# A change to a kernel

A Trainium2 kernel in raw Bass. Each change is traced through the code before it is run; then its result is given, and at the end why.

## The inputs

From the reference program:

~~~python
D_MODEL = 1024
BATCH = 1
SEQ = 256
DEPTH = 2
N_MIXERS = 4
GRID_W = 64
CONV_K = 5
NORM_EPS = 1e-6
GDN_HEADS = 8
GDN_DK = 128
GDN_DV = 128
GDN_CHUNK = 64
GDN_QK = GDN_HEADS * GDN_DK
GDN_V = GDN_HEADS * GDN_DV
GDN_CONV_CH = 2 * GDN_QK + GDN_V
GDN_IN = GDN_CONV_CH + GDN_V + 4 * GDN_HEADS
SSD_INNER = 2 * D_MODEL
SSD_HEADDIM = 64
SSD_HEADS = SSD_INNER // SSD_HEADDIM
SSD_GROUPS = 4
SSD_STATE = 128
SSD_CHUNK = 64
SSD_BC = SSD_GROUPS * SSD_STATE
SSD_CONV_CH = SSD_INNER + 2 * SSD_BC
SSD_IN = SSD_INNER + SSD_CONV_CH + 2 * SSD_HEADS
SWA_HEADS = 16
SWA_KV_HEADS = 4
SWA_HEADDIM = 64
SWA_WINDOW = 128
SWA_IN = (SWA_HEADS + 2 * SWA_KV_HEADS) * SWA_HEADDIM
SWA_OUT = SWA_HEADS * SWA_HEADDIM
ROPE_THETA = 10000.0
NA_HEADS = 16
NA_HEADDIM = 64
NA_ROWS = 8
NA_COLS = 16
NA_WIDTH = NA_HEADS * NA_HEADDIM
NA_IN = 3 * NA_WIDTH
PEER_HEADS = 8
PEER_NKEYS = 128
PEER_EXPERTS = PEER_NKEYS * PEER_NKEYS
PEER_QDIM = 256
PEER_HALF = PEER_QDIM // 2
PEER_TOPK = 16
~~~

The reference program's inputs, by name, type and shape:

~~~text
x: float32 [1, 256, 1024]
norm_mix: float32 [2, 1024]
norm_ffn: float32 [2, 1024]
norm_final: float32 [1024]
gdn_w_in: float32 [1, 1024, 4128]
gdn_conv: float32 [1, 5, 3072]
gdn_a_log: float32 [1, 2, 8]
gdn_dt_bias: float32 [1, 2, 8]
gdn_norm: float32 [1, 128]
gdn_w_out: float32 [1, 1024, 1024]
ssd_w_in: float32 [1, 1024, 5184]
ssd_conv: float32 [1, 5, 3072]
ssd_conv_b: float32 [1, 3072]
ssd_a_log: float32 [1, 2, 32]
ssd_dt_bias: float32 [1, 2, 32]
ssd_d: float32 [1, 32]
ssd_norm: float32 [1, 2048]
ssd_w_out: float32 [1, 2048, 1024]
swa_w_in: float32 [0, 1024, 1536]
swa_sink: float32 [0, 16]
swa_w_out: float32 [0, 1024, 1024]
na_w_in: float32 [0, 1024, 3072]
na_rpb: float32 [0, 16, 15, 31]
na_w_out: float32 [0, 1024, 1024]
peer_w_q: float32 [2, 1024, 2048]
peer_keys: float32 [2, 8, 2, 128, 128]
peer_u: float32 [2, 16384, 1024]
peer_v: float32 [2, 16384, 1024]
~~~

## The kernel

This version passes the check below. Parts that the changes do not touch are left out, as marked.

~~~python
from contextlib import ExitStack
import numpy as np
import concourse.bass as bass
from concourse import mybir
F32 = mybir.dt.float32
F32R = mybir.dt.float32r
U32 = mybir.dt.uint32
ALU = mybir.AluOpType
ACT = mybir.ActivationFunctionType
AX = mybir.AxisListType
P = 128
D = 1024
KD = D // P
T = 256
NT = T // P
EPS = 1e-6
TAPS = 5
GH = 8
GC = 3 * GH
GSYS = 2 * GH * NT
GB = GSYS // 4
LEVELS = 7
SH = 32
SP_ = 64
SG = 4
SR = SH // SG
SI = SH * SP_
SX = SI // P
SC = SX + 2 * SG
PH = 8
HP = 2 * PH
TOPK = 16
# ... lines 33 to 35 left out
EARLY = 48
def host_constants():
    j, i = np.arange(P)[:, None], np.arange(P)[None, :]
    rows = [j == i, j <= i, j >= i, j < i, j > i, np.ones((P, P)), np.broadcast_to(i, (P, P))]
    levels = []
# ... lines 41 to 46 left out
C_EYE, C_UPI, C_LOI, C_UPS, C_LOS, C_ONE, C_IOTA, C_ALL = range(8)
# ... lines 48 to 65 left out
def hybrid_encoder(nc, a, out):
    order, at, tables = weight_stream(a)
    ctx = ExitStack()
    with ctx:
        def sb(name, shape, dt=F32):
            return ctx.enter_context(nc.sbuf_tensor(name, shape, dt))
        def sem(name):
            return ctx.enter_context(nc.semaphore(name))
        PS = [ctx.enter_context(nc.psum_tensor(f"bank{i}", [P, 512], F32)) for i in range(8)]
        def cutter(tensor, size):
            at_column = [0]
            def take(*shape, dt=None):
                n = int(np.prod(shape))
                v = tensor[:, at_column[0]:at_column[0] + n]
                at_column[0] += n
                assert at_column[0] <= size, at_column
                if dt is not None:
                    v = v.bitcast(dt)
                if len(shape) > 1:
                    names = "abcd"[:len(shape)]
                    v = v.rearrange(f"p ({' '.join(names)}) -> p {' '.join(names)}", **dict(zip(names, shape)))
                return v
            return take
# ... lines 89 to 92 left out
        def flat(v, names):
            return v.rearrange(f"p {names} -> p ({names})")
        x_sb = sb("x_sb", [P, NT, D])
        hT = [sb("hT_" + s, [P, KD, T], F32R) for s in ("hi", "lo")]
        ring = sb("ring", [P, RING, D])
        w_part = [sb("w_" + s, [P, SPLIT, D // 2], F32R) for s in ("hi", "lo")]
        p_ag = [sb("p_ag_" + s, [P, 2, T], F32R) for s in ("hi", "lo")]
# ... lines 100 to 106 stand in the diff
        ident = const[:, C_EYE, :]
        upper = const[:, C_UPI, :]
# ... lines 109 to 121 stand in the diff
        g_gain = take(1, P)
        take = cutter(arena, P * T)
        g_feat = take(GC, T)
        g_tok = take(NT, GC, P)
# ... lines 126 to 129 left out
        g_Y = take(GSYS, P)
        spare = take(2048)
        g_pad = flat(g_Y, "s d")[:, 0:4 * 260].rearrange("p (s w) -> p s w", s=4)
        g_acc = flat(g_Y, "s d")[:, 1040:1040 + 4 * T].rearrange("p (s w) -> p s w", s=4)
        g_E = g_feat[:, 2 * GH:3 * GH, :]
# ... lines 135 to 141 stand in the diff
        g_S = g_Y[:, 16:32, :]
        g_vp = g_AT[:, 0:16, :]
        g_inter = g_AT[:, 16:32, :]
        g_o = g_TT[:, 0:16, :]
        g_sq = g_TT[:, 16:32, :]
        s_conv = tiny(SC, TAPS)
# ... lines 148 to 154 stand in the diff
        s_tok = take(NT, SI)
        s_siluz = take(NT, SI)
        s_y = take(NT, SI)
        s_skip = take(NT, SI)
# ... lines 159 to 165 stand in the diff
        s_gain = arena[:, 25600:25600 + SI]
        take = cutter(arena, P * T)
        take(EARLY * T)
        p_qT = take(HP, T)
        p_s = take(NT, HP, P)
        p_cand = take(NT * PH, TOPK * TOPK)
        p_kT = flat(p_cand, "h k")[:, 0:HP * P].rearrange("p (h k) -> p h k", h=HP)
        p_hot = flat(p_qT, "h t").rearrange("p (h k) -> p h k", h=NT * PH)
        p_top = take(NT, HP, TOPK)
# ... lines 175 to 179 left out
        p_abf = take(2, NT * PH, TOPK)
        p_key = take(2, NT * PH, TOPK)
        p_gate = take(NT * PH, TOPK)
        p_sum, p_rsum = take(NT * PH), take(NT * PH)
# ... lines 184 to 193 stand in the diff
        half_used = sem("half_used")
# ... lines 195 to 212 stand in the diff
            sp.dma_start(x_sb[:, :, :], a["x"]).then_inc(x_loaded, 16)
            def load_unit(n):
# ... lines 215 to 252 left out
        def _(pe):
            def mm(o, w, r, first=True, last=True):
                return pe.matmul(o, w, r, start=first, stop=last)
# ... lines 256 to 289 left out
            def rows_of(n, src, first, last_one, it=0, step=0):
                for hf in range(2):
                    s = half(n, hf, it, step)
                    for t in range(NT):
                        last = part_mm(PS[4 + 2 * t + hf][:, :], lambda p: src(p, t),
                                       lambda p: w_part[p][:, s, :], first, last_one)
                    last.then_inc(half_used, 1)
            def by_channel(name, bank):
# ... lines 298 to 309 stand in the diff
                last.then_inc(SEM["g_gate_ps"], 1)
                def turn_tok(gi):
                    pe.wait_ge(SEM["g_silued"], 2 * gi + 2)
                    if gi == 0:
                        pe.wait_ge(SEM["g_zs"], 4)
                    if gi >= 4:
                        pe.wait_ge(SEM["g_toksb"], gi - 3)
# ... lines 317 to 334 left out
                last.then_inc(SEM["g_cum"], 1)
                turn_tok(11)
                pe.wait_ge(SEM["g_qk"], 2)
                for gi in range(GH):
                    if gi >= 4:
                        pe.wait_ge(SEM["g_backsb"], gi - 3)
                    for e in range(2):
                        for t in range(NT):
# ... lines 343 to 356 stand in the diff
                    if h >= 2:
                        pe.wait_ge(SEM["g_KE"], h - 1)
# ... lines 359 to 362 left out
                    last.then_inc(SEM["g_kq"], 1)
# ... lines 364 to 447 left out
            def ssd():
# ... lines 449 to 487 left out
                mm(PS[2][0:SH, 3 * P:4 * P], s_da[:, 1, r], lower).then_inc(SEM["s_cum"], 1)
                pe.wait_ge(SEM["s_silued"], SC)
                pe.wait_ge(SEM["s_toksb"], SX // 2)
                for g in range(SG):
                    if g >= 2:
                        pe.wait_ge(SEM["s_cb"], g - 1)
                    for st in range(NT):
# ... lines 495 to 509 stand in the diff
                        pe.wait_ge(SEM["s_y"], 2 * (g - 1))
                    pe.wait_ge(SEM["s_m"], h + 1)
                    o = slice(h % SR * SP_, (h % SR + 1) * SP_)
# ... lines 513 to 516 left out
                    mm(PS[b + 1][:, o], s_M[:, h % 2, 1, 0, :], x1, False, True).then_inc(SEM["s_yps"], 1)
# ... lines 518 to 558 left out
                    pe.wait_ge(SEM["p_gelu"], it * tiles + (P * lyr + i - 1))
                columns(PS[i % 2][:, 0:T], n, it, 8)
            def values(lyr, i, n, it=0, tiles=0, first=False, last_one=False):
                pe.wait_ge(SEM["p_ag"], it * tiles + (P * lyr + i + 1))
                rows_of(n, lambda p, t: p_ag[p][:, i % 2, t * P:(t + 1) * P], first, last_one, it, 8)
            def experts(lyr):
# ... lines 565 to 575 left out
                for t in range(NT):
                    last = pe.transpose(PS[7][:, t * P:(t + 1) * P], flat(p_gate[:, t * PH:(t + 1) * PH, :], "h k"), ident)
                last.then_inc(SEM["p_Tps"], 1)
                pe.wait_ge(SEM["p_gelu"], P * lyr + EARLY)
                def tokens16(it, first=False):
# ... lines 581 to 588 stand in the diff
                    tokens16(it)
                n1, n2 = n0 + EARLY, n0 + 2 * EARLY
                for i in range(4):
                    values(lyr, i, n1 + i, first=i == 0)
# ... lines 593 to 596 left out
                pe.wait_ge(SEM["p_mul"], 64 * (lyr + 1))
# ... lines 598 to 600 left out
                with pe.Fori(0, (P - EARLY) // 2 - 1) as it:
                    hidden(lyr, i + 2, n2 + 3, it, 2)
                    values(lyr, i + 1, n2 + 4, it, 2)
# ... lines 604 to 610 stand in the diff
            route(0)
            experts(0)
            turn_h(2)
# ... lines 614 to 618 left out
        def _(dve):
            chain = [0]
            def link(ins):
                chain[0] += 1
                ins.then_inc(dve_chain, 1)
                dve.wait_ge(dve_chain, chain[0])
            def wide(v, n):
                return v.rearrange("p (a o) -> p a o", o=1).to_broadcast([v.shape[0], v.shape[1], n])
            def rows(v, n):
                return v.rearrange("p (o c) -> p o c", o=1).to_broadcast([v.shape[0], n, v.shape[1]])
# ... lines 629 to 639 left out
            def norm(i):
                norm_stats(i)
                for t in range(NT):
                    dve.tensor_scalar(h_tok[:, t, :], x_sb[:, t, :], n_rstd[:, t:t + 1], None, ALU.mult).then_inc(n_h, 1)
                for k in range(KD):
                    if k % 2 == 0:
# ... lines 646 to 651 stand in the diff
                dve.tensor_tensor(hT[1][:, 2 * b:2 * b + 2, :], PS[b][:, :].rearrange("p (e t) -> p e t", e=2),
                                  hT[0][:, 2 * b:2 * b + 2, :].bitcast(F32), ALU.subtract).then_inc(oT_lo, 1)
            def rest_of_unit(n, it=0, step=0):
                for hf in range(2):
                    dve.wait_ge(hi_ready, it * step + (2 * n + hf + 1))
                    s = (2 * n + hf) % SPLIT
                    dve.tensor_tensor(w_part[1][:, s, :], ring[:, n % RING, hf * 512:(hf + 1) * 512],
                                      w_part[0][:, s, :].bitcast(F32), ALU.subtract).then_inc(lo_ready, 1)
# ... lines 660 to 665 left out
            def conv(m, pad, acc, taps, padded, conved, silued):
# ... lines 667 to 671 left out
                for j in range(1, TAPS):
                    ins = dve.scalar_tensor_tensor(o, pad[:, m % 4, j:j + T], taps[:, m, j:j + 1], o, ALU.mult, ALU.add)
# ... lines 674 to 677 left out
            def gdn():
# ... lines 679 to 685 left out
                dve.scalar_tensor_tensor(g_ab, g_mx, -2.0, g_z, ALU.mult, ALU.add).then_inc(SEM["g_gateb"], 1)
                dve.wait_ge(SEM["g_gact"], 1)
                link(dve.tensor_tensor(g_z, g_mx, g_ab, ALU.add))
                dve.scalar_tensor_tensor(g_g, g_z, -1.0, rows(g_nega, NT), ALU.mult, ALU.mult).then_inc(SEM["g_gg"], 1)
                def tok_copy(gi):
                    dve.wait_ge(SEM["g_tokps"], gi + 1)
                    dve.tensor_copy(g_tok[:, :, 2 * gi:2 * gi + 2, :],
                                    PS[4 + gi % 4][:, :].rearrange("p (t e d) -> p t e d", t=NT, e=2)
                                    ).then_inc(SEM["g_toksb"], 1)
                for m in range(GC):
                    conv(m, g_pad, g_acc, g_conv, SEM["g_padded"], SEM["g_conved"], SEM["g_silued"])
                    if m >= 5 and m % 2:
                        tok_copy((m - 5) // 2)
# ... lines 699 to 704 stand in the diff
                dve.tensor_scalar(g_ms, g_ss, 1.0, EPS, ALU.mult, ALU.add).then_inc(SEM["g_mean"], 1)
                dve.wait_ge(SEM["g_root"], 1)
                polish(g_ms, g_root, g_inv, g_new, g_rstd)
                dve.wait_ge(SEM["g_toksb"], 12)
                for t in range(NT):
                    v = g_tok[:, t, 0:2 * GH, :]
                    dve.tensor_tensor(v, v, wide(g_rstd[:, t, :], P), ALU.mult).then_inc(SEM["g_qk"], 1)
                dve.wait_ge(SEM["g_exps"], 2)
# ... lines 713 to 723 left out
                    dve.tensor_tensor(g_E[:, h, :], g_E[:, h, :], flat(tmp, "c d"), ALU.add).then_inc(SEM["g_logE"], 1)
# ... lines 725 to 729 left out
                    dve.scalar_tensor_tensor(QE, b[:, T:2 * T], P ** -0.5, g_E[:, h, :], ALU.mult, ALU.mult).then_inc(SEM["g_KE"], 1)
# ... lines 731 to 744 left out
                for n in range(LEVELS * GB):
                    level, b = divmod(n, GB)
                    Tb, TTb = g_T[:, 4 * b:4 * b + 4, :], g_TT[:, 4 * b:4 * b + 4, :]
                    def bank(i):
# ... lines 749 to 762 left out
                def bank(i):
# ... lines 764 to 805 left out
            def ssd():
# ... lines 807 to 812 left out
                dve.scalar_tensor_tensor(s_ab, s_mx, -2.0, s_z, ALU.mult, ALU.add).then_inc(SEM["s_gateb"], 1)
                dve.wait_ge(SEM["s_gact"], 1)
                link(dve.tensor_tensor(s_dt, s_mx, s_ab, ALU.add))
                dve.scalar_tensor_tensor(s_da, s_dt, -1.0, rows(s_nega, NT), ALU.mult, ALU.mult).then_inc(SEM["s_da"], 1)
                def tok_copy(gi):
                    dve.wait_ge(SEM["s_tokps"], gi + 1)
                    dve.tensor_copy(s_tok[:, :, gi * T:(gi + 1) * T],
                                    PS[4 + gi % 4][:, :].rearrange("p (t w) -> p t w", t=NT)).then_inc(SEM["s_toksb"], 1)
                for m in range(SC):
                    conv(m, s_pad, s_acc, s_conv, SEM["s_padded"], SEM["s_conved"], SEM["s_silued"])
                    if m >= 5 and m % 2 and (m - 5) // 2 < SX // 2:
                        tok_copy((m - 5) // 2)
# ... lines 825 to 830 stand in the diff
                        v = PS[6 + g % 2][:, st * T + st * P:st * T + (st + 1) * P]
                        w = PS[6 + g % 2][:, st * T + (1 - st) * P:st * T + (2 - st) * P]
                        dve.tensor_tensor(s_CB[:, g, st, 0, :], v, upper, ALU.mult)
                        dve.tensor_tensor(s_CB[:, g, st, 1, :], v, lower, ALU.mult)
                        last = dve.tensor_copy(s_CB[:, g, st, 2, :], w)
                    last.then_inc(SEM["s_cb"], 1)
                dve.wait_ge(SEM["s_cb"], SG)
                def decay(h):
                    dve.wait_ge(SEM["s_bc"], h + 1)
                    if h >= 2:
                        dve.wait_ge(SEM["s_mv"], h - 1)
# ... lines 842 to 845 left out
                    last.then_inc(SEM["s_d"], 1)
                def weigh(h):
                    g = h // SR
                    dve.wait_ge(SEM["s_e"], h + 1)
# ... lines 850 to 860 stand in the diff
                        dve.wait_ge(SEM["s_yps"], SR * (g + 1))
                        v = slice(g * 512, (g + 1) * 512)
                        dve.tensor_tensor(s_y[:, lt, v], PS[2 + 2 * (g % 2) + lt][:, :], s_skip[:, lt, v], ALU.add).then_inc(SEM["s_y"], 1)
                dve.wait_ge(SEM["s_skip"], 2)
# ... lines 865 to 873 left out
                dve.tensor_scalar(s_ms, s_ss, 1.0 / 512, EPS, ALU.mult, ALU.add).then_inc(SEM["s_mean"], 1)
# ... lines 875 to 895 left out
            def route(lyr):
# ... lines 897 to 904 left out
                first = halves[:, :, 0, :].rearrange("p h (k o) -> p h k o", o=1)
# ... lines 906 to 923 left out
                for e in range(2):
# ... lines 925 to 928 left out
                    link(dve.tensor_reduce(p_key[:, e], hot, AX.X, ALU.add))
                dve.wait_ge(SEM["p_exd"], lyr + 1)
                link(dve.tensor_reduce(p_sum, p_gate, AX.X, ALU.add))
                link(dve.reciprocal(p_rsum, p_sum))
# ... lines 933 to 945 stand in the diff
                    dve.tensor_tensor(v, PS[q % 4][:, :].rearrange("p (t i) -> p i t", t=4)[:, 0:EARLY, :], v,
# ... lines 947 to 954 stand in the diff
                tokens16(0, True)
                with dve.Fori(1, T // 16) as it:
# ... lines 957 to 959 left out
            def experts(lyr):
# ... lines 961 to 969 left out
                    dve.wait_ge(SEM["p_ag_hi"], it * tiles + (count + 1))
                def early(i, it=0, tiles=0):
                    if tiles or i >= 2:
                        dve.wait_ge(half_used, it * 8 + 2 * (n1 + i - 1))
                    row = flat(p_map[:, bass.ds(it * tiles + i, 1), :], "i t") if tiles else p_map[:, i, :]
                    parts(i, row, it, tiles)
                def late(i, it=0, tiles=0):
                    dve.wait_ge(SEM["p_gelu"], it * tiles + (P * lyr + i + 1))
                    row = flat(p_map[:, bass.ds(it * tiles + i, 1), :], "i t") if tiles else p_map[:, i, :]
                    v = p_act[:, i % 2, :]
                    dve.tensor_tensor(v, v, row, ALU.mult).then_inc(SEM["p_gated"], 1)
                    dve.wait_ge(SEM["p_gated"], it * tiles + ((P - EARLY) * lyr + i - EARLY + 1))
# ... lines 982 to 1023 left out
            for t in range(NT):
                ins = dve.scalar_tensor_tensor(x_sb[:, t, :], x_sb[:, t, :], n_rstd[:, t:t + 1], last_gain, ALU.mult, ALU.mult)
            ins.then_inc(SEM["finished"], 1)
        @block.scalar
        def _(act):
            def copy(o, i, scale=1.0):
                return act.activation(o, i, ACT.Copy, scale=scale)
# ... lines 1031 to 1041 left out
            def norm_squares(i):
                for t in range(NT):
                    act.activation(h_junk, x_sb[:, t, :], ACT.Square, accum_out=n_ss[:, t:t + 1]).then_inc(n_sq, 1)
                    act.wait_ge(n_sq, 2 * i + t + 1)
                act.wait_ge(n_mean, i + 1)
                act.activation(n_root, n_ms, ACT.Sqrt).then_inc(n_rooted, 1)
            def norm(i):
                if i:
# ... lines 1050 to 1060 stand in the diff
                return act.activation(ab, ab, ACT.Ln, bias=1.0)
            def gdn():
                for hf in range(2):
                    for q in range(KD // 2):
                        split(at[("gz", hf, q)] + 2)
# ... lines 1066 to 1071 stand in the diff
                softplus_tail(g_ab, SEM["g_gexp"], 1).then_inc(SEM["g_gact"], 1)
                def silu(m):
                    act.wait_ge(SEM["g_conved"], m + 1)
                    act.activation(g_feat[:, m, :], g_acc[:, m % 4, :], ACT.Silu).then_inc(SEM["g_silued"], 1)
                act.wait_ge(SEM["g_pads"], 1)
                for m in range(GC):
                    split_half(at[("gq", m)] + 2, 0)
                    act.wait_ge(half_used, 2 * (at[("gq", m)] + 1))
                    if m >= 4:
                        act.wait_ge(SEM["g_conved"], m - 3)
                    copy(g_pad[:, m % 4, 2:2 + T], PS[m % 2][:, 0:T]).then_inc(SEM["g_padded"], 1)
# ... lines 1083 to 1105 stand in the diff
                    act.wait_ge(SEM["g_backps"], gi + 1)
                    copy(g_feat[:, 2 * gi:2 * gi + 2, :], PS[4 + gi % 4][:, :].rearrange("p (e t) -> p e t", e=2)).then_inc(SEM["g_backsb"], 1)
                for h in range(GH):
                    act.wait_ge(SEM["g_logE"], h + 1)
                    act.activation(g_E[:, h, :], g_E[:, h, :], ACT.Exp).then_inc(SEM["g_E"], 1)
                for n in range(GB, LEVELS * GB):
                    b = n % GB
                    act.wait_ge(SEM["g_Yps"], n + 1)
                    copy(g_Y[:, 4 * b:4 * b + 4, :], PS[n % 2][:, :].rearrange("p (s d) -> p s d", s=4)).then_inc(SEM["g_Y"], 1)
# ... lines 1115 to 1124 left out
            def ssd():
# ... lines 1126 to 1138 left out
                for m in range(SC):
                    split_half(at[("sx", m)] + 2, 0)
                    act.wait_ge(half_used, 2 * (at[("sx", m)] + 1))
                    if m >= 4:
                        act.wait_ge(SEM["s_conved"], m - 3)
                    copy(s_pad[:, m % 4, 2:2 + T], PS[m % 2][:, 0:T]).then_inc(SEM["s_padded"], 1)
                    split_half(at[("sx", m)] + 2, 1)
                    if m:
# ... lines 1147 to 1153 stand in the diff
                        act.wait_ge(SEM["s_yg"], 2 * g + t + 1)
                        act.activation(s_junk, s_y[:, t, g * 512:(g + 1) * 512], ACT.Square,
                                       accum_out=s_ss[:, t, g:g + 1]).then_inc(SEM["s_ss"], 1)
                        act.wait_ge(SEM["s_ss"], 2 * g + t + 1)
# ... lines 1158 to 1164 stand in the diff
                    v = s_E[:, h % 2, :, 0:2, :].rearrange("p t e d -> p t (e d)")
                    act.activation(v, v, ACT.Exp).then_inc(SEM["s_e"], 1)
                    if h > SR and h % SR == 5:
                        group_squares(h // SR - 1)
                group_squares(SG - 1)
                act.wait_ge(SEM["s_mean"], 1)
                act.activation(s_root, s_ms, ACT.Sqrt).then_inc(SEM["s_root"], 1)
# ... lines 1172 to 1191 left out
            def experts(lyr):
# ... lines 1193 to 1201 left out
                def late(i, n, it=0, tiles=0):
# ... lines 1203 to 1205 left out
                        act.wait_ge(SEM["p_ag"], it * tiles + (P * lyr + i - 1))
                    act.activation(p_act[:, i % 2, :], PS[i % 2][:, 0:T], ACT.Gelu).then_inc(SEM["p_gelu"], 1)
# ... lines 1208 to 1212 left out
                        early(i, it, 4)
                act.wait_ge(SEM["p_ex"], lyr + 1)
# ... lines 1215 to 1227 stand in the diff
                late(i0, n2)
                late(i0 + 1, n2 + 1)
                split(n2 + 4)
# ... lines 1231 to 1234 left out
                late(P - 2, n3 - 5)
                split(n3 - 2)
# ... lines 1237 to 1242 stand in the diff
            gdn()
            norm(1)
# ... lines 1245 to 1254 left out
        def _(pool):
            def rows(v, n):
# ... lines 1257 to 1264 stand in the diff
                     (s_bias, a["ssd_dt_bias"].partition_broadcast(P)), (s_alog, a["ssd_a_log"].partition_broadcast(P)),
                     (s_D, a["ssd_d"].partition_broadcast(P))]
            assert len(loads) == N_SMALL
            for o, i in loads:
                pool.dma_start(o, i).then_inc(small_loaded, 16)
            def rest_of_unit(n, it=0, step=0):
                for hf in range(2):
                    pool.wait_ge(hi_ready, it * step + (2 * n + hf + 1))
                    s = (2 * n + hf) % SPLIT
                    pool.tensor_tensor(w_part[1][:, s, :], ring[:, n % RING, hf * 512:(hf + 1) * 512],
                                       w_part[0][:, s, :].bitcast(F32), ALU.subtract).then_inc(lo_ready, 1)
# ... lines 1276 to 1278 left out
            def early_experts(lyr, start):
                rest_of_units(start, tables[lyr] + 2)
                with pool.Fori(0, EARLY // 4) as it:
                    for q in range(4):
                        rest_of_unit(tables[lyr] + 2 + q, it, 8)
            def load_keys(lyr):
                pool.wait_ge(x_added, 8 * lyr + 4)
                pool.dma_start(p_kT, a["peer_kT"][lyr]).then_inc(keys_loaded, 16)
            rest_of_units(0, at[("go", 2)])
            pool.wait_ge(small_loaded, 16 * N_SMALL)
            pool.wait_ge(SEM["g_zs"], 4)
            for t in range(NT):
                v = g_siluz[:, t, :].rearrange("p (h d) -> p h d", h=GH)
                pool.tensor_tensor(v, v, rows(g_gain[:, 0, :], GH), ALU.mult).then_inc(SEM["g_gz"], 1)
# ... lines 1293 to 1310 left out
                pool.tensor_tensor(g_tok[:, c, 0:GH, :], QE[:, :, c, :], rows(upper, GH), ALU.mult).then_inc(SEM["g_P"], 1)
                pool.tensor_tensor(g_PTb[:, :, c, :], QE[:, :, c, :], rows(lower, GH), ALU.mult).then_inc(SEM["g_P"], 1)
# ... lines 1313 to 1319 left out
            pool.wait_ge(SEM["s_silued"], SC)
            pool.dma_start(s_gain, a["ssd_norm"].partition_broadcast(P)).then_inc(gain_loaded, 16)
            pool.wait_ge(SEM["s_toksb"], SX // 2)
            for t in range(NT):
                v = s_tok[:, t, :].rearrange("p (h d) -> p h d", h=SH)
                pool.tensor_tensor(s_skip[:, t, :].rearrange("p (h d) -> p h d", h=SH), v, wide(s_D, SP_),
# ... lines 1326 to 1331 stand in the diff
                if h > SR and h % SR == 4 or h == SH - 1:
                    g = h // SR - (h != SH - 1)
                    for t in range(NT):
                        pool.wait_ge(SEM["s_y"], 2 * g + t + 1)
                        v = s_y[:, t, g * 512:(g + 1) * 512]
                        pool.tensor_tensor(v, v, s_siluz[:, t, g * 512:(g + 1) * 512], ALU.mult).then_inc(SEM["s_yg"], 1)
# ... lines 1338 to 1340 left out
def layout(i):
# ... lines 1342 to 1352 left out
    masks, levels = host_constants()
# ... lines 1354 to 1362 left out
        "gdn_conv": taps(i["gdn_conv"][0]), "gdn_a_log": c(i["gdn_a_log"][0].reshape(-1)),
# ... lines 1364 to 1386 left out
~~~

## The check

Each version is built for the chip and then run in the instruction-level simulator with its race detector on. The run must end, and the outputs must be finite and agree with the reference within bounds. A version can fail by a data race, a semaphore race, a deadlock, NaN or inf, wrong values, a read of memory that it has not written, or a refusal by the build. The simulator fills memory that was never written with NaN and refuses most reads of bytes that still belong to an earlier tile.

## Change 1, to the kernel above

~~~diff
--- before.py
+++ after.py
@@ -100,7 +100,7 @@
         const = sb("const", [P, C_ALL, P])
         arena = sb("arena", [P, P * T])
         work = sb("work", [P, 1792])
-        small = sb("small", [P, 2048])
+        small = sb("small", [P, 1660])
         h_tok = arena[:, 14336:14336 + NT * D].rearrange("p (t d) -> p t d", t=NT)
         h_junk = arena[:, 18432:18432 + D]
         last_gain = ring[:, 0, :]
@@ -109,13 +109,15 @@
         lower = const[:, C_LOI, :]
         ones = const[:, C_ONE, :]
         iota = const[:, C_IOTA, :]
-        tiny = cutter(small, 2048)
+        tiny = cutter(small, 1660)
         norm_w = tiny(4, KD)
         n_ss, n_ms, n_root, n_inv, n_new, n_rstd = (tiny(NT) for _ in range(6))
-        g_ss, g_ms, g_root, g_inv, g_new, g_rstd = (tiny(NT, 2 * GH) for _ in range(6))
+        g_scratch = tiny(512)
+        g_tiny = cutter(g_scratch, 512)
+        g_ss, g_ms, g_root, g_inv, g_new, g_rstd = (g_tiny(NT, 2 * GH) for _ in range(6))
         g_conv = tiny(GC, TAPS)
         g_bias, g_alog, g_nega = (tiny(2 * GH) for _ in range(3))
-        g_z, g_mx, g_ab, g_g, g_beta, g_gc, g_gt, g_wx, g_eg, g_egq = (tiny(NT, 2 * GH) for _ in range(10))
+        g_z, g_mx, g_ab, g_g, g_beta, g_gc, g_gt, g_wx, g_eg, g_egq = (g_tiny(NT, 2 * GH) for _ in range(10))
         take = cutter(work, 1792)
         levels = take(LEVELS * P).bitcast(mybir.dt.float16).rearrange("p (l d) -> p l d", d=P)
         g_wg = take(KD, 4 * GH)
@@ -135,7 +137,6 @@
         g_tmp = g_Y[:, 0:16, :]
         g_KE = spare[:, 0:512].rearrange("p (s w) -> p s w", s=2)
         g_PTb = spare.rearrange("p (h c d) -> p h c d", h=GH, c=NT)
-        g_row = spare[0:GH, 1024:1536]
         g_mask = g_tok[:, 0, 0:GH, :]
         g_vn = g_T
         g_kS = g_Y[:, 0:16, :]
@@ -148,7 +149,9 @@
         s_cbias = tiny(SC)
         s_wg = work[:, 0:KD * 2 * SH].rearrange("p (k c) -> p k c", k=KD)
         s_bias, s_alog, s_nega, s_D = tiny(2 * SH), tiny(2 * SH), tiny(2 * SH), tiny(SH)
-        s_z, s_mx, s_ab, s_dt, s_da, s_ac, s_nac = (tiny(NT, 2 * SH) for _ in range(7))
+        s_dt, s_da, s_ac, s_nac = (tiny(NT, 2 * SH) for _ in range(4))
+        over_g = cutter(g_scratch, 512)
+        s_z, s_mx, s_ab = (over_g(NT, 2 * SH) for _ in range(3))
         s_ss, s_ms, s_root, s_inv, s_new, s_rstd = (tiny(NT, SG) for _ in range(6))
         take = cutter(arena, P * T)
         s_feat = take(SC, T)
@@ -159,7 +162,6 @@
         s_CB = take(SG, NT, 3, P)
         s_pad = take(4, 260)
         s_acc = take(4, T)
-        s_row = take(2 * T)[0:SH, :]
         s_E = take(2, NT, 3, P)
         s_M = take(2, NT, 3, P)
         s_junk = take(512)
@@ -184,10 +186,15 @@
         p_map = arena[:, :].rearrange("p (i t) -> p i t", i=P)
         take = cutter(work, 1792)
         p_T = take(3, T)
-        p_A = take(4, P)
-        p_B = take(4, P)
+        p_A = take(8, P)
+        p_B = [flat(v[:, :, :], "s t").rearrange("p (s d) -> p s d", s=4) for v in p_ag]
+        p_minus = g_scratch[:, 0:T]
+        p_sq = g_scratch[:, T:2 * T].rearrange("p (s d) -> p s d", s=2)
         p_act = work[:, 0:2 * T].rearrange("p (s t) -> p s t", s=2)
+        row = [flat(p[0:SH, :, :], "s t") for p in p_ag]
+        pick = hT[0][0:SH, 0, 0:SH]
         x_loaded, small_loaded, gain_loaded = sem("x_loaded"), sem("small_loaded"), sem("gain_loaded")
+        const_loaded = sem("const_loaded")
         last_gain_loaded = sem("last_gain_loaded")
         landed = [sem(f"unit_landed{i}") for i in range(RING)]
         hi_ready, lo_ready = sem("hi_ready"), sem("lo_ready")
@@ -195,18 +202,18 @@
         dve_chain = sem("dve_chain")
         n_sq, n_mean, n_rooted, n_h, n_hTps, n_hT = (sem("n_" + s) for s in (
             "squares", "mean", "root", "h", "hT_psum", "hT"))
-        n_hTlo, oT_lo, keys_loaded, s_wg_loaded = sem("n_hT_lo"), sem("oT_lo"), sem("keys_loaded"), sem("s_wg_loaded")
+        row_hi, row_lo, picks, n_hTlo, oT_lo, keys_loaded, s_wg_loaded = sem("row_hi"), sem("row_lo"), sem("picks"), sem("n_hT_lo"), sem("oT_lo"), sem("keys_loaded"), sem("s_wg_loaded")
         x_added = sem("x_added")
         oT_psum, oT_ready, o_ready = sem("oT_psum"), sem("oT_ready"), sem("o_ready")
         SEM = {s: sem(s) for s in (
-            "g_gate_ps g_zs g_pads g_padded g_conved g_silued g_gateb g_gact g_gexp g_gg g_betas g_cum g_cumsb g_exps g_rows "
-            "g_tokps g_toksb g_sqsum g_junk g_mean g_root g_qk g_backps g_backsb g_bc g_dexp g_logE g_E g_kq g_KE g_A g_P g_mask g_Yps g_Y "
+            "g_gate_ps g_zs g_pads g_padded g_conved g_silued g_gateb g_gact g_gexp g_gg g_betas g_cum g_cumsb g_exps "
+            "g_tokps g_toksb g_sqsum g_mean g_root g_qk g_backps g_backsb g_bc g_dexp g_logE g_E g_kq g_KE g_A g_P g_mask g_Yps g_Y "
             "g_Zps g_T g_kS g_U0 g_vn0 g_S1ps g_S1 g_RQ g_v1 g_int g_U1 g_vn1 g_Ops g_O g_osum g_omean g_oroot g_gz "
-            "s_gate_ps s_gateb s_gexp s_pads s_mv s_yg s_zs s_padded s_conved s_silued s_gact s_sp s_da s_cum s_nac s_rowsps s_rows s_tokps s_toksb s_skip "
+            "s_gate_ps s_gateb s_gexp s_pads s_mv s_yg s_zs s_padded s_conved s_silued s_gact s_sp s_da s_cum s_nac s_tokps s_toksb s_skip "
             "s_cbps s_cb s_cbl s_bc s_d s_e s_m s_yps s_y s_ss s_mean s_root "
-            "p_qps p_q p_sps p_s p_top p_ex p_exd p_key p_Tps p_T p_hot p_mapps p_map p_mul p_gelu p_gated p_ag_hi p_ag "
+            "p_qps p_q p_sps p_s p_top p_ex p_exd p_key p_Tps p_Tsb p_hot p_hotS p_hotB p_sq p_mapps p_map p_mul p_gelu p_gated p_ag_hi p_ag "
             "finished stored").split()}
-        N_SMALL = 13
+        N_SMALL = 11
         block = ctx.enter_context(nc.Block())
         @block.sync
         def _(sp):
@@ -298,12 +305,17 @@
                 columns(PS[bank][:, 0:T], at[name])
             def out_row(name, k, tiles):
                 rows_of(at[(name, k)], lambda p, t: hT[p][:, k % KD, t * P:(t + 1) * P], k == 0, k == tiles - 1)
+            def spread_row(bank, h, heads):
+                w = pick[0:heads, h:h + 1].to_broadcast([heads, P])
+                mm(bank[:, :], w, row[0][0:heads, :], True, False)
+                return mm(bank[:, :], w, row[1][0:heads, :], False, True)
             def gate_logits(o, wg, k, t):
                 mm(o, hT[0][:, k, t * P:(t + 1) * P].bitcast(F32), wg[:, k, :], k == 0, False)
                 return mm(o, hT[1][:, k, t * P:(t + 1) * P].bitcast(F32), wg[:, k, :], False, k == KD - 1)
             def gdn():
                 for hf in range(2):
                     by_token(("gz", hf), 4 + 2 * hf)
+                pe.wait_ge(small_loaded, 16 * N_SMALL)
                 for t in range(NT):
                     for k in range(KD):
                         last = gate_logits(PS[2][:, t * 32:(t + 1) * 32], g_wg, k, t)
@@ -343,14 +355,13 @@
                             last = pe.transpose(PS[4 + gi % 4][:, (2 * e + t) * P:(2 * e + t + 1) * P],
                                                 g_tok[:, t, 2 * gi + e, :], ident)
                     last.then_inc(SEM["g_backps"], 1)
-                pe.wait_ge(SEM["g_rows"], 1)
+                pe.wait_ge(picks, 1)
+                pe.wait_ge(row_lo, 1)
                 pe.wait_ge(SEM["g_padded"], GC)
                 for h in range(GH):
                     if h >= 2:
                         pe.wait_ge(SEM["g_dexp"], h - 1)
-                    pick = const[0:GH, C_EYE, h:h + 1].to_broadcast([GH, P])
-                    mm(PS[h % 2][:, 0:T], pick, g_row[:, 0:T])
-                    mm(PS[h % 2][:, T:2 * T], pick, g_row[:, T:2 * T]).then_inc(SEM["g_bc"], 1)
+                    spread_row(PS[h % 2], h, GH).then_inc(SEM["g_bc"], 1)
                     if h == 0:
                         pe.wait_ge(SEM["g_cumsb"], 1)
                         pe.wait_ge(SEM["g_backsb"], GH)
@@ -495,15 +506,14 @@
                         last = mm(PS[6 + g % 2][:, st * T:(st + 1) * T], s_feat[:, SX + g, st * P:(st + 1) * P],
                                   s_feat[:, SX + SG + g, :])
                     last.then_inc(SEM["s_cbps"], 1)
-                pe.wait_ge(SEM["s_rows"], 1)
+                pe.wait_ge(picks, 2)
+                pe.wait_ge(row_lo, 2)
                 pe.wait_ge(SEM["s_nac"], 1)
                 pe.wait_ge(SEM["s_padded"], SC)
                 def spread(h):
                     if h >= 2:
                         pe.wait_ge(SEM["s_e"], h - 1)
-                    pick = const[0:SH, C_EYE, h:h + 1].to_broadcast([SH, P])
-                    mm(PS[h % 2][:, 0:T], pick, s_row[:, 0:T])
-                    mm(PS[h % 2][:, T:2 * T], pick, s_row[:, T:2 * T]).then_inc(SEM["s_bc"], 1)
+                    spread_row(PS[h % 2], h, SH).then_inc(SEM["s_bc"], 1)
                 def y_head(h):
                     g, b = h // SR, 2 + 2 * (h // SR % 2)
                     if h % SR == 0 and g >= 2:
@@ -581,8 +591,11 @@
                     for u in range(16):
                         if not first and u % 4 == 0:
                             pe.wait_ge(SEM["p_mul"], it * 4 + (64 * lyr + u // 4 - 3))
-                        pe.wait_ge(SEM["p_hot"], it * 16 + (T * lyr + u + 1))
-                        mm(PS[u // 4][:, u % 4 * P:(u % 4 + 1) * P], p_B[:, u % 4, :], p_A[:, u % 4, :]
+                        if u % 4 == 0:
+                            pe.wait_ge(SEM["p_hotB"], it * 4 + (64 * lyr + u // 4 + 1))
+                        made = 2 * (u // 4) + u % 2 + 1
+                        pe.wait_ge(SEM["p_hot" if u % 4 < 2 else "p_hotS"], it * 8 + (T // 2 * lyr + made))
+                        mm(PS[u // 4][:, u % 4 * P:(u % 4 + 1) * P], p_B[u // 4 % 2][:, u % 4, :].bitcast(F32), p_A[:, u % 8, :]
                            ).then_inc(SEM["p_mapps"], 1)
                 tokens16(0, True)
                 with pe.Fori(1, T // 16) as it:
@@ -604,7 +617,7 @@
                     hidden(lyr, i + 3, n2 + 5, it, 2)
                     values(lyr, i + 2, n2 + 6, it, 2)
                 values(lyr, P - 1, n0 + 2 * P - 1, last_one=True)
-            pe.wait_ge(small_loaded, 16 * N_SMALL)
+            pe.wait_ge(const_loaded, 32)
             turn_h(0)
             gdn()
             turn_h(1)
@@ -646,6 +659,10 @@
                         dve.wait_ge(n_hT, KD * i + k + 2)
                     dve.scalar_tensor_tensor(hT[1][:, k, :], PS[k // 2][:, (k % 2) * T:(k % 2 + 1) * T], norm_w[:, i, k:k + 1],
                                              hT[0][:, k, :].bitcast(F32), ALU.mult, ALU.subtract).then_inc(n_hTlo, 1)
+            def rest_of_rows(i, heads):
+                dve.wait_ge(row_hi, i + 1)
+                dve.tensor_tensor(row[1][0:heads, :], PS[2][0:heads, :], row[0][0:heads, :].bitcast(F32),
+                                  ALU.subtract).then_inc(row_lo, 1)
             def rest_of_oT(base, gi):
                 dve.wait_ge(oT_ready, base + gi + 1)
                 b = gi % 4
@@ -699,6 +716,7 @@
                 dve.wait_ge(SEM["g_cum"], 1)
                 link(dve.tensor_copy(flat(g_gc, "t c"), PS[3][:, 0:32]))
                 dve.tensor_tensor(flat(g_gt, "t c"), PS[3][:, 32:64], flat(g_gc, "t c"), ALU.subtract).then_inc(SEM["g_cumsb"], 1)
+                rest_of_rows(0, GH)
                 tok_copy(10)
                 tok_copy(11)
                 dve.wait_ge(SEM["g_sqsum"], GH)
@@ -825,6 +843,7 @@
                 dve.wait_ge(SEM["s_cum"], 1)
                 link(dve.tensor_copy(flat(s_ac, "t c"), PS[3][:, 0:128]))
                 dve.tensor_scalar(s_nac, s_ac, -1.0, None, ALU.mult).then_inc(SEM["s_nac"], 1)
+                rest_of_rows(1, SH)
                 for g in range(SG):
                     dve.wait_ge(SEM["s_cbps"], g + 1)
                     for st in range(NT):
@@ -850,11 +869,10 @@
                     if h >= 2:
                         dve.wait_ge(SEM["s_yps"], h - 1)
                     for st in range(NT):
-                        for part in (0, 1, 2):
-                            d = part if part < 2 else st
+                        for d in range(2):
                             last = dve.scalar_tensor_tensor(
-                                s_M[:, h % 2, st, part, :], s_CB[:, g, st, part, :], s_dt[:, st, d * SH + h:d * SH + h + 1],
-                                s_E[:, h % 2, st, part, :], ALU.mult, ALU.mult)
+                                s_M[:, h % 2, st, d, :], s_CB[:, g, st, d, :], s_dt[:, st, d * SH + h:d * SH + h + 1],
+                                s_E[:, h % 2, st, d, :], ALU.mult, ALU.mult)
                     last.then_inc(SEM["s_mv"], 1)
                 def group_out(g):
                     for lt in range(NT):
@@ -933,13 +951,18 @@
                 dve.tensor_tensor(p_gate, p_gate, wide(p_rsum, TOPK), ALU.mult).then_inc(SEM["p_key"], 1)
                 dve.wait_ge(SEM["p_Tps"], lyr + 1)
                 dve.tensor_copy(flat(p_T[:, 0:2], "e t"), PS[6][:, :])
-                link(dve.tensor_copy(p_T[:, 2], PS[7][:, 0:T]))
-                def one_hot(it, u, first):
-                    if not first or u >= 4:
-                        dve.wait_ge(SEM["p_mapps"], it * 16 + (T * lyr + u - 3))
-                    tok = bass.ds(it * 16 + u, 1)
-                    dve.tensor_scalar(p_A[:, u % 4, :], iota, p_T[:, 0, tok], p_T[:, 2, tok], ALU.is_equal, ALU.mult)
-                    dve.tensor_scalar(p_B[:, u % 4, :], iota, p_T[:, 1, tok], None, ALU.is_equal).then_inc(SEM["p_hot"], 1)
+                dve.tensor_copy(p_T[:, 2], PS[7][:, 0:T])
+                dve.tensor_scalar(p_minus, PS[7][:, 0:T], -1.0, None, ALU.mult).then_inc(SEM["p_Tsb"], 1)
+                dve.wait_ge(SEM["p_Tsb"], lyr + 1)
+                def one_hots(it, q, first):
+                    if not first or q >= 2:
+                        dve.wait_ge(SEM["p_mapps"], it * 16 + (T * lyr + 4 * q - 4))
+                    keys = p_T[:, 1, bass.ds(it * 16 + 4 * q, 4)].rearrange("p (t o) -> p t o", o=1).to_broadcast([P, 4, P])
+                    dve.tensor_tensor(p_B[q % 2], rows(iota, 4), keys, ALU.is_equal).then_inc(SEM["p_hotB"], 1)
+                    for e in range(2):
+                        tok = bass.ds(it * 16 + (4 * q + e), 1)
+                        dve.tensor_scalar(p_A[:, 4 * (q % 2) + e, :], iota, p_T[:, 0, tok], p_T[:, 2, tok],
+                                          ALU.is_equal, ALU.mult).then_inc(SEM["p_hot"], 1)
                 def gate_early(it, q):
                     dve.wait_ge(SEM["p_map"], it * 4 + (64 * lyr + q + 1))
                     v = p_map[:, 0:EARLY, bass.ds(it * 16 + 4 * q, 4)]
@@ -947,8 +970,7 @@
                                       ALU.mult).then_inc(SEM["p_mul"], 1)
                 def tokens16(it, first=False):
                     for q in range(4):
-                        for e in range(4):
-                            one_hot(it, 4 * q + e, first)
+                        one_hots(it, q, first)
                         if not first or q >= 2:
                             gate_early(it, q - 2)
                 dve.wait_ge(SEM["p_gelu"], P * lyr + EARLY)
@@ -1050,11 +1072,15 @@
                     act.wait_ge(x_added, 4 * i)
                 else:
                     act.wait_ge(x_loaded, 16)
-                    act.wait_ge(small_loaded, 16 * N_SMALL)
                 norm_squares(i)
+                if i == 0:
+                    act.wait_ge(const_loaded, 32)
                 for k in range(KD):
                     act.wait_ge(n_hTps, 4 * i + k // 2 + 1)
                     copy(hT[0][:, k, :], PS[k // 2][:, (k % 2) * T:(k % 2 + 1) * T], norm_w[:, i, k:k + 1]).then_inc(n_hT, 1)
+            def rows_out(heads):
+                copy(row[0][0:heads, :], PS[2][0:heads, :]).then_inc(row_hi, 1)
+                copy(pick, const[0:SH, C_EYE, 0:SH]).then_inc(picks, 1)
             def softplus_tail(ab, exps, n):
                 act.activation(ab, ab, ACT.Exp).then_inc(exps, 1)
                 act.wait_ge(exps, n)
@@ -1066,6 +1092,7 @@
                     act.wait_ge(half_used, 2 * (at[("gz", hf, 3)] + 1))
                     for t in range(NT):
                         act.activation(g_siluz[:, t, hf * 512:(hf + 1) * 512], PS[4 + 2 * hf + t][:, :], ACT.Silu).then_inc(SEM["g_zs"], 1)
+                act.wait_ge(small_loaded, 16 * N_SMALL)
                 act.wait_ge(SEM["g_gateb"], 1)
                 act.activation(g_beta, PS[2][:, 0:64].rearrange("p (t c) -> p t c", t=NT)[:, :, 16:32], ACT.Sigmoid).then_inc(SEM["g_betas"], 1)
                 act.activation(g_nega, g_alog, ACT.Exp)
@@ -1083,23 +1110,21 @@
                     split_half(at[("gq", m)] + 2, 1)
                     if m:
                         silu(m - 1)
-                    if m >= 5 and m % 2 and (m - 5) // 2 < GH:
-                        gi = (m - 5) // 2
+                    if m >= 7 and m % 2 and (m - 7) // 2 < GH:
+                        gi = (m - 7) // 2
                         act.wait_ge(SEM["g_toksb"], gi + 1)
+                        if gi:
+                            act.wait_ge(SEM["g_sqsum"], gi)
                         for t in range(NT):
                             for e in range(2):
-                                last = act.activation(h_junk[:, 0:P], g_tok[:, t, 2 * gi + e, :],
+                                last = act.activation(h_junk[:, (2 * t + e) * P:(2 * t + e + 1) * P], g_tok[:, t, 2 * gi + e, :],
                                                       ACT.Square, accum_out=g_ss[:, t, 2 * gi + e:2 * gi + e + 1])
-                                if 2 * t + e < 3:
-                                    last.then_inc(SEM["g_junk"], 1)
-                                    act.wait_ge(SEM["g_junk"], 3 * gi + 2 * t + e + 1)
                         last.then_inc(SEM["g_sqsum"], 1)
-                        act.wait_ge(SEM["g_sqsum"], gi + 1)
                 silu(GC - 1)
                 act.wait_ge(SEM["g_cumsb"], 1)
                 act.activation(g_eg, g_gc, ACT.Exp).then_inc(SEM["g_exps"], 1)
                 act.activation(g_wx, g_gt, ACT.Exp).then_inc(SEM["g_exps"], 1)
-                copy(g_row, PS[2][0:GH, :]).then_inc(SEM["g_rows"], 1)
+                rows_out(GH)
                 act.wait_ge(SEM["g_mean"], 1)
                 act.activation(g_root, g_ms, ACT.Sqrt).then_inc(SEM["g_root"], 1)
                 for gi in range(GH):
@@ -1147,7 +1172,7 @@
                         silu(m - 1)
                 silu(SC - 1)
                 act.wait_ge(SEM["s_cum"], 1)
-                copy(s_row, PS[2][0:SH, :]).then_inc(SEM["s_rows"], 1)
+                rows_out(SH)
                 act.wait_ge(SEM["s_nac"], 1)
                 def group_squares(g):
                     for t in range(NT):
@@ -1158,7 +1183,7 @@
                 for h in range(SH):
                     act.wait_ge(SEM["s_bc"], h + 1)
                     if h >= 2:
-                        act.wait_ge(SEM["s_mv"], h - 1)
+                        act.wait_ge(SEM["s_m"], h - 1)
                     act.wait_ge(SEM["s_d"], h + 1)
                     act.activation(s_E[:, h % 2, 0, 2, :], PS[h % 2][:, P:2 * P], ACT.Exp, bias=s_nac[:, 0, h:h + 1])
                     act.activation(s_E[:, h % 2, 1, 2, :], PS[h % 2][:, T:T + P], ACT.Exp, bias=s_nac[:, 1, SH + h:SH + h + 1])
@@ -1215,13 +1240,31 @@
                 act.activation(p_gate, p_gate, ACT.Exp).then_inc(SEM["p_exd"], 1)
                 for i in range(EARLY - 4, EARLY):
                     early(i)
-                def maps16(it):
+                def weighed_rows(it, q, first):
+                    if not first or q >= 2:
+                        act.wait_ge(SEM["p_mapps"], it * 16 + (T * lyr + 4 * q - 4))
+                    for e in range(2):
+                        tok = bass.ds(it * 16 + (4 * q + 2 + e), 1)
+                        act.activation(p_sq[:, e, :], iota, ACT.Square, bias=p_T[:, 0, tok], scale=-1.0).then_inc(SEM["p_sq"], 1)
+                    for e in range(2):
+                        tok = bass.ds(it * 16 + (4 * q + 2 + e), 1)
+                        act.wait_ge(SEM["p_sq"], it * 8 + (T // 2 * lyr + 2 * q + e + 1))
+                        act.activation(p_A[:, 4 * (q % 2) + 2 + e, :], p_sq[:, e, :], ACT.Relu, bias=p_T[:, 2, tok],
+                                       scale=p_minus[:, tok]).then_inc(SEM["p_hotS"], 1)
+                def late_map(it, q):
+                    act.wait_ge(SEM["p_mapps"], it * 16 + (T * lyr + 4 * q + 4))
+                    copy(p_map[:, EARLY:P, bass.ds(it * 16 + 4 * q, 4)],
+                         PS[q % 4][:, :].rearrange("p (t i) -> p i t", t=4)[:, EARLY:P, :]).then_inc(SEM["p_map"], 1)
+                def maps16(it, first=False):
                     for q in range(4):
-                        act.wait_ge(SEM["p_mapps"], it * 16 + (T * lyr + 4 * q + 4))
-                        copy(p_map[:, EARLY:P, bass.ds(it * 16 + 4 * q, 4)],
-                             PS[q][:, :].rearrange("p (t i) -> p i t", t=4)[:, EARLY:P, :]).then_inc(SEM["p_map"], 1)
-                with act.Fori(0, T // 16) as it:
+                        weighed_rows(it, q, first)
+                        if not first or q:
+                            late_map(it, q - 1)
+                act.wait_ge(SEM["p_Tsb"], lyr + 1)
+                maps16(0, True)
+                with act.Fori(1, T // 16) as it:
                     maps16(it)
+                late_map(T // 16, -1)
                 with act.Fori(0, EARLY // 4) as it:
                     for i in range(4):
                         split(n1 + i + 2, it, 8)
@@ -1237,6 +1280,8 @@
                 late(P - 1, n3 - 3)
                 split(n3)
                 split(n3 + 1)
+            act.dma_start(const[:, :, :], a["const"]).then_inc(const_loaded, 16)
+            act.dma_start(norm_w, a["norms"]).then_inc(const_loaded, 16)
             split(0)
             split(1)
             norm(0)
@@ -1257,8 +1302,7 @@
                 return v.rearrange("p (o c) -> p o c", o=1).to_broadcast([v.shape[0], n, v.shape[1]])
             def wide(v, n):
                 return v.rearrange("p (a o) -> p a o", o=1).to_broadcast([v.shape[0], v.shape[1], n])
-            loads = [(const[:, :, :], a["const"]), (levels, a["levels"]), (norm_w, a["norms"]),
-                     (g_conv, a["gdn_conv"]), (g_wg, a["gdn_gates"]),
+            loads = [(levels, a["levels"]), (g_conv, a["gdn_conv"]), (g_wg, a["gdn_gates"]),
                      (g_bias, a["gdn_dt_bias"].partition_broadcast(P)), (g_alog, a["gdn_a_log"].partition_broadcast(P)),
                      (g_gain[:, 0, :], a["gdn_norm"].partition_broadcast(P)),
                      (s_conv, a["ssd_conv"]), (s_cbias, a["ssd_conv_b"]),
@@ -1326,6 +1370,13 @@
                                    ALU.mult).then_inc(SEM["s_skip"], 1)
             pool.wait_ge(SEM["s_zs"], 8)
             for h in range(SH):
+                pool.wait_ge(SEM["s_e"], h + 1)
+                if h >= 2:
+                    pool.wait_ge(SEM["s_yps"], h - 1)
+                for st in range(NT):
+                    pool.scalar_tensor_tensor(s_M[:, h % 2, st, 2, :], s_CB[:, h // SR, st, 2, :],
+                                              s_dt[:, st, st * SH + h:st * SH + h + 1], s_E[:, h % 2, st, 2, :],
+                                              ALU.mult, ALU.mult)
                 pool.wait_ge(SEM["s_mv"], h + 1)
                 m = s_M[:, h % 2]
                 pool.tensor_tensor(m[:, :, 0, :], m[:, :, 0, :], m[:, :, 1, :], ALU.add).then_inc(SEM["s_m"], 1)
~~~

### Trace

1. Hunks in order.
- `small` goes from 2048 to 1660 columns; gdn's small tiles move into `g_scratch` (512).
- `g_row` and `s_row` go; `s_z, s_mx, s_ab` lie over `g_scratch`; `s_E`, `s_M`, `s_junk` move down 512 columns.
- `p_A` gets 8 slots, `p_B` lies over `p_ag`, `p_minus`/`p_sq` over `g_scratch`, `row` over `p_ag`, `pick` over `hT[0]`.
- Semaphores `const_loaded`, `row_hi`, `row_lo`, `picks`, `p_Tsb`, `p_hotS`, `p_hotB`, `p_sq` arrive; `N_SMALL` becomes 11.
- PE: `spread_row` with F32R hi and lo, new waits in `tokens16`.
- DVE: `rest_of_rows`, two `s_M` parts instead of three, `one_hots`.
- ACT: `rows_out`, later squares with fewer waits, `weighed_rows`, delayed `late_map`, two DMAs.
- Pool: two fewer loads, and part 2 of `s_M`.

2. Do the cutters fit? g_scratch: 6·32 + 10·32 = 512, exact. `small`: 32 + 12 + 512 + 120 + 48 + 120 + 24 + 192 + 32 + 512 + 48 = 1652 of 1660. `over_g` uses 384. `work`: 768 + 1024 = 1792, exact. Any further `tiny` call in a left-out line is not visible; the printed ones fit.

3. Does the shifted `s_E` meet `s_gain` at 25600..27648? Taking the printed sizes in order, `s_CB` ends at 25600, `s_pad` at 26640 and `s_acc` at 27664. `s_E` starts there, above 27648. No overlap.

4. Who loads `const` and `norm_w` before use? ACT issues both and a wait for 32 needs both full counts, which is the safe value by the Trainium skill's DMA page. ACT waits before its first `norm_w` read, PE before `turn_h(0)`. DVE reads `norm_w` only after `n_hT` from ACT. The Pool list counts 6 + 2 + 3 = 11, matching `N_SMALL`. PE waits `small_loaded` before `g_wg`, and ACT before `g_alog`. DVE's gate input follows PE's gate matmuls; its exact wait is in left-out lines.

5. May `pick` overwrite `hT[0][0:32, 0, 0:32]`? In gdn `rows_out(GH)` follows `half_used` waits for all 24 `gq` units, so the projections have been read; gate logits precede `g_cum`, which ACT reaches through `g_cumsb`. PE takes `pick` after `picks` 1. The next to write `hT` are ACT and DVE, from the output transposes, which need the head results that the spreads feed. In ssd the same holds with `sx` units, `s_cum` and `picks` 2.

6. `row` shares bytes with `p_ag`, idle until the experts. ACT writes hi from PS[2], increments `row_hi`; DVE then reads PS[2] and writes lo, increments `row_lo`. Could ACT and DVE collide in PS[2], or PE write it early? `dve.wait_ge(row_hi, i + 1)` orders the reads, and PE waits `row_lo` before spreading. Between `g_cum` and that wait the printed PE work uses banks 4 to 7. Hi plus lo against an exact 1.0 accumulates in one bank, start then stop, N = 512: one bank exactly.

7. Can DVE stall at `row_hi`? ACT needs `g_conved` 24, `g_cumsb` and squares up to `g_toksb` 8. DVE has already done `tok_copy` 0..9 and `g_cumsb`. ACT never needs copies 10 or 11 there. In ssd ACT's `rows_out` precedes its `s_nac` wait, so no cycle.

8. Squares: m = 7, 9, .., 21 gives gi = 0..7. Four junk slices of 128 are disjoint, and `g_sqsum` gi is awaited before reuse. The stretch is 512 columns inside `h_junk`, which is 1024 wide. From the sizes, with left-out takes of `g_siluz` and three 4096-column systems, it would lie in the system buffers, filled only later. DVE's `g_sqsum` wait of GH = 8 matches eight increments; the last ACT instruction stands for the four, and the skill calls ACT strict FIFO.

9. Does reuse of `g_scratch` race? `s_z` is written after norm(1), past all gdn output. `p_minus` and `p_sq` come after gdn and before `s_z` in layer 0, and after ssd in layer 1. Layer 1 writes `p_minus` only after layer 0's maps and experts. Closed.

10. Pool part 2: `pool.scalar_tensor_tensor` takes SBUF operands only and a [P,1] scalar; the skill bans Pool from PSUM alone and does not say whether Pool has this operation. `s_e` h+1 covers `s_E` part 2, written earlier on ACT. The index `st * SH + h` equals the old one with d = st. `s_yps` h−1 frees slot h%2 from head h−2. PE reads after `s_m`, incremented by a later Pool instruction; each core takes its share in order and completion needs all eight, so part 2 is written by then. ACT now waits `s_m` h−1, which covers Pool's read of head h−2 and, through `s_mv`, DVE's.

11. Deadlock through that new wait? At h = 12 Pool increments `s_m` 13 before it waits `s_y`; ACT at 13 needs only `s_m` 12. DVE can reach weigh(13) with `s_e` 14. ACT then waits `s_yg`, as it did before. No new cycle.

12. Token counts per 16: `p_hot` 8, `p_hotS` 8, `p_hotB` 4, `p_sq` 8; per layer 128, 128, 64, 128, matching `T // 2 * lyr` and `64 * lyr`. u = 0: `p_hot` 1; u = 2: `p_hotS` 1; u = 15: `p_hotS` 8. Slots: u%8 equals 4·(q%2)+e, DVE taking e = 0, 1 and ACT 2, 3. Middle trip it = 1, q = 0: wait 12, so previous q = 2, the slot's last user, is done. q = 2 first: wait 4, q = 0 done.

13. Values: `Square(-iota + a)` is an exact integer, 0 at the match. `Relu(g - g·sq)` gives g at 0, exactly 0 at 1, and negative cut to 0 elsewhere; g is a softmax gate. Is `p_sq` safe? Relu awaits `p_sq`, so Squares on one slice are ordered too. The next Square overwrites a slice that the previous Relu read on the same FIFO engine without its own wait; the read comes first in that queue. This is the thinnest spot on ACT.

14. `late_map(it, -1)` reads PS[3], columns it·16−4, wait it·16; the final call waits 256 and writes 252..255. DVE at q gates q−2, which ACT maps after `weighed_rows(q-1)`, whose wait is 4q−8. PE for chunk c needs chunk c−4 gated; DVE before chunk c has gated up to c−3, enough for PE's c−2. No cycle.

15. `p_B` over `p_ag`: DVE's last `p_mul` follows `p_map`, which follows all 256 `p_mapps`, so later `p_ag` writes are ordered behind PE's reads. ACT's `late` writes `p_act` over `p_T` after the same 256. F32R ones, read as F32, are exact.

16. Every printed wait meets its count. The riskiest access is Pool's unsignalled write of `s_M` part 2, closed by the later `s_m` increment on the same engine; remaining doubt sits in that operation's legality on Pool and in step 13's reuse. The forecast is a pass.

Verdict before the run: it passes the check (chance of passing: 77 in 100).

### Result

The version was refused by the build.

~~~text
ValueError: I-13155: Engine Pool is invalid for TensorScalarPtr instruction. Must be DVE. A scalar_tensor_tensor runs only on the Vector engine (DVE), and the compiler refuses the program. Use nc.vector.scalar_tensor_tensor
  line 1434, in kernel: hybrid_encoder(nc, a, out)
  line 1299, in hybrid_encoder: @block.gpsimd
  line 1377, in _: pool.scalar_tensor_tensor(s_M[:, h % 2, st, 2, :], s_CB[:, h // SR, st, 2, :],
~~~

## Trying a fix

The message refuses `scalar_tensor_tensor` on Pool: it becomes a TensorScalarPtr instruction, which must run on DVE. Its line 1377 is the call in the `for st in range(NT)` loop, reached through lines 1299 and 1434. The change set this off by moving part 2 of `s_M` from DVE's `weigh` to Pool. Step 10 left the operation's legality open. A repair has to form `s_CB` times `s_E` times the `s_dt` column on Pool with instructions that Pool already runs. Plain `tensor_tensor` multiplies do it: one product for both `st`, then one in-place multiply per `st` by the broadcast column. The second stage reads the first stage's output, so a semaphore must separate them. Returning part 2 to DVE would undo the move. No other printed Pool call uses this operation.

~~~diff
--- before.py
+++ after.py
@@ -211,5 +211,5 @@
             "g_Zps g_T g_kS g_U0 g_vn0 g_S1ps g_S1 g_RQ g_v1 g_int g_U1 g_vn1 g_Ops g_O g_osum g_omean g_oroot g_gz "
             "s_gate_ps s_gateb s_gexp s_pads s_mv s_yg s_zs s_padded s_conved s_silued s_gact s_sp s_da s_cum s_nac s_tokps s_toksb s_skip "
-            "s_cbps s_cb s_cbl s_bc s_d s_e s_m s_yps s_y s_ss s_mean s_root "
+            "s_cbps s_cb s_cbl s_bc s_d s_e s_cross s_m s_yps s_y s_ss s_mean s_root "
             "p_qps p_q p_sps p_s p_top p_ex p_exd p_key p_Tps p_Tsb p_hot p_hotS p_hotB p_sq p_mapps p_map p_mul p_gelu p_gated p_ag_hi p_ag "
             "finished stored").split()}
@@ -1374,10 +1374,14 @@
                 if h >= 2:
                     pool.wait_ge(SEM["s_yps"], h - 1)
+                m = s_M[:, h % 2]
+                pool.tensor_tensor(m[:, :, 2, :], s_CB[:, h // SR, :, 2, :], s_E[:, h % 2, :, 2, :],
+                                   ALU.mult).then_inc(SEM["s_cross"], 1)
+                pool.wait_ge(SEM["s_cross"], 3 * h + 1)
                 for st in range(NT):
-                    pool.scalar_tensor_tensor(s_M[:, h % 2, st, 2, :], s_CB[:, h // SR, st, 2, :],
-                                              s_dt[:, st, st * SH + h:st * SH + h + 1], s_E[:, h % 2, st, 2, :],
-                                              ALU.mult, ALU.mult)
+                    v = m[:, st, 2, :]
+                    dt = s_dt[:, st, st * SH + h:st * SH + h + 1].to_broadcast([P, P])
+                    pool.tensor_tensor(v, v, dt, ALU.mult).then_inc(SEM["s_cross"], 1)
+                pool.wait_ge(SEM["s_cross"], 3 * h + 3)
                 pool.wait_ge(SEM["s_mv"], h + 1)
-                m = s_M[:, h % 2]
                 pool.tensor_tensor(m[:, :, 0, :], m[:, :, 0, :], m[:, :, 1, :], ALU.add).then_inc(SEM["s_m"], 1)
                 if h > SR and h % SR == 4 or h == SH - 1:
~~~

Pool now runs only `tensor_tensor` here, so the named refusal cannot recur. `s_cross` rises by 3 a head; the waits for 3h + 1 and 3h + 3 count Pool's own increments and cannot close a cycle. Both complete before `s_m`, so PE's reads and ACT's reuse of `s_E` stay covered. The extra rounding order is harmless. The refusal came while building, so later faults may still be hidden: the broadcast F32R `pick`, or the reuse of `p_sq`. Chance of passing: 74 in 100.

The patched version failed with a data race.

~~~text
RaceCondition: Single-core race (core 0)
WRITE(small) without proper synchronization with prior op READ(small) which is Activation instruction #478, but this WRITE is only synchronized with Activation instructions through #477.
Prior Instruction I-10704 : ACT Activation wait:S[p_sq]>=1 out=[dt.float32@work_set+1024:[[1792, 128], [1, 128]]] in=[dt.float32@small_set+300:[[1660, 128], [1, 128]], dt.float32@work_set+514:[[1792, 128], [1, 1]], dt.float32@small_set+46:[[1660, 128], [1, 1]], 0] func=ActivationFunctionType.Relu  update:S[p_hotS]++1
Current Instruction I-10707 : ACT Activation out=[dt.float32@small_set+300:[[1660, 128], [1, 128]]] in=[dt.float32@const_set+768:[[896, 128], [1, 128]], dt.float32@work_set+6:[[1792, 128], [1, 1]], -1, 0] func=ActivationFunctionType.Square  update:S[p_sq]++1
~~~

### A second try, on top of the first

The run shows the first fault gone: the program builds, and a race that the refusal hid now appears. The current instruction I-10707 is a Square writing 128 columns of `small` from 300, one slice of `p_sq`. The prior Relu I-10704, ACT instruction #478, reads those columns; the Square is ordered only after #477. The Relu waits for `p_sq` 1 and increments `p_hotS`, so it is e = 0 of q = 0, and the Square belongs to q = 1. The `p_mapps` wait starts at q = 2 and reaches back two groups, but `p_sq` has one pair of slices, reused every group. This is step 13's thinnest spot. Before quarter q, 2q Relus of the layer's first block have run, and 8 more per `it`, so ACT must wait for that `p_hotS` count.

~~~diff
--- before.py
+++ after.py
@@ -1242,4 +1242,6 @@
                     early(i)
                 def weighed_rows(it, q, first):
+                    if not first or q:
+                        act.wait_ge(SEM["p_hotS"], it * 8 + (T // 2 * lyr + 2 * q))
                     if not first or q >= 2:
                         act.wait_ge(SEM["p_mapps"], it * 16 + (T * lyr + 4 * q - 4))
~~~

At q = 1 the wait asks for 2, at q = 0 of trip `it` for 8 `it` plus 128 per layer. Each equals the Relus that ACT has already issued, so both slices are read before either Square and no cycle can form. The first group of layer 1 is covered by the last `p_mapps` wait, which PE reaches after every `p_hotS`. Nothing is added to memory. Remaining risk lies in later expert code and in values not yet compared. Chance of passing: 83 in 100.

The patched version passed the check.

The pass confirms that plain `tensor_tensor` calls cure the refusal and that the `p_hotS` wait cures the race for the check; it was not run on a chip. Part 2 stays on Pool. The wait is a little wider than the race needs: Square e = 0 also waits for the previous group's Relu e = 1. A wait before each Square for 2q + e - 1, with the same `it` and layer terms, would be narrower. No run tested the 3h + 3 wait alone.

## Why change 1 failed

Two rules decide. The first comes from the builder: `scalar_tensor_tensor` runs only on DVE, whatever its operands. Before the change, DVE's `weigh` issued all three parts of `s_M`, so the rule was kept.

The second comes from the race detector: a write such as the next group's Square, over bytes that an earlier Relu reads, needs a wait or an explicit drain that covers that read, even though both are on ACT. Queue order does not count there. The `p_sq` semaphore orders each Relu after its Square, but not the next group's Square after that Relu. Before the change ACT had no `p_sq` buffer, and DVE made both one-hots, waiting for `p_mapps` before it reused a slot.

On a chip. The build refuses this version, so no program exists and nothing reaches a chip.

The trace in hindsight. Step 10 went wrong. It tested operand memory and scalar shape and took the absence of a ban as permission; step 16 kept the doubt but still forecast a pass. The printed code gave a warning: every printed Pool compute call in the earlier kernel is `tensor_tensor`, while every printed `scalar_tensor_tensor` call is on `dve`. That pattern proves no ban, but it made this the one operation newly put on Pool.

Step 13 found the second fault's place and let it go: "the read comes first in that queue". The first try's run showed that the check does not accept queue order there, and the patched version passes with a wait on the Relus' own count. The layout of step 2 holds: it puts `p_sq` at column 300 of `small`, where the race was reported.

To carry over. When a change moves an instruction to another engine, settle first whether that engine has that operation. An operation that no printed line of the earlier kernel issues on Pool, such as `scalar_tensor_tensor`, stays an open question until a rule settles it. For a reused buffer, look for the wait that covers its last read, on the same engine too.
